# A change to a kernel

A Trainium2 kernel in raw Bass. Each change is traced through the code before it is run; then its result is given, and at the end why.

## The inputs

From the reference program:

~~~python
D_MODEL = 1024
BATCH = 1
SEQ = 256
DEPTH = 2
N_A_LAYERS = DEPTH // 2
N_B_LAYERS = DEPTH - N_A_LAYERS
A_CHUNK = 128
A_GROUPS = 8
A_WIDTH = 2 * D_MODEL
A_GROUP_DIM = A_WIDTH // A_GROUPS
B_HEADS = 16
B_HEAD_DIM = D_MODEL // B_HEADS
B_BLOCK = 256
B_TOPK = 3
B_QCHUNK = 32
N_EXPERTS = 64
TOP_K = 8
N_GROUPS = 8
TOPK_GROUPS = 4
EXPERT_DIM = 256
SHARED_DIM = 256
ROUTED_SCALE = 2.5
MOE_ROW_BLOCK = 128
RMS_EPS = 1e-6
LN_EPS = 1e-5
NEG_INF = -1e30
POOL_GROUPS = 4
POOL_GROUP_DIM = 128
POOL_WIDTH = POOL_GROUPS * POOL_GROUP_DIM
POOL_WINDOWS = (2, 4, 8, 16)
LRU_HEADS = 10
LRU_HEAD_DIM = 128
LRU_WIDTH = LRU_HEADS * LRU_HEAD_DIM
CONV_WIDTH = 4
LRU_C = 8.0
D_FF = 2816
EPS = 1e-6
IN_WIDTH = POOL_WIDTH + 2 * LRU_WIDTH + 2 * D_MODEL
_drawn_inputs = setup_inputs
def setup_inputs(seed=0):
    out = dict(first_inputs(seed))
    for name, value in second_inputs(seed + 1).items():
        if name != "x":
            out[name + "_2"] = value
    return out
def setup_inputs(seed=0):
    import zlib
    import numpy as np
    out = dict(_drawn_inputs(seed))
    spreads = {}
    factors = {'norm_mix': 8.0,
     'norm_ffn': 2.809,
     'a_b_in': 8.0,
     'a_ln_g': 8.0,
     'a_ln_b': 8.0,
     'a_b_s': 8.0,
     'kv_norm': 8.0,
     'kv_ada_b': 8.0,
     'norm_ffn1_2': 4.689,
     'norm_mix_2': 3.841,
     'pool_b_2': 54.765,
     'conv_b_2': 3.251,
     'lru_b_a_2': 48.228,
     'lru_b_x_2': 24.067,
     'norm_ffn2_2': 5.632,
     'final_norm_2': 8.777}
    for name, (base, spread) in spreads.items():
        noise = np.random.default_rng([zlib.crc32(name.encode()), seed]).standard_normal(out[name].shape)
        drawn = base * np.exp(spread * noise) if base else spread * noise
        out[name] = __import__('jax').numpy.asarray(drawn.astype(out[name].dtype))
    for name, factor in factors.items():
        out[name] = (out[name] * factor).astype(out[name].dtype)
    return out
~~~

## The kernel

This version passes the check below. Parts that the changes do not touch are left out, as marked.

~~~python
import math
from contextlib import ExitStack
import concourse.bass as bass
from concourse import mybir
F32 = mybir.dt.float32
F32R = mybir.dt.float32r
U32 = mybir.dt.uint32
ALU = mybir.AluOpType
ACT = mybir.ActivationFunctionType
AX = mybir.AxisListType
P = 128
D = 1024
K = D // P
S = 256
# ... lines 15 to 23 left out
DH = 64
PAIRS = HEADS // 2
KEYS = 3 * P
SLOTS = 64
OVER = 32
GONE_RANK = 1000
BASE_RING = 3
LATES = (32, 4)
# ... lines 32 to 37 stand in the diff
PADC = CONV - 1
LAYERS = 2
UNIT = 2048
RING = 4
# ... lines 42 to 48 left out
VECTORS = [0, 1, 2, 3, 4, 6, 7, 12, 13, 8, 9, 10, 5, 11]
FILLS = {"ada_first": (0, 2), "ada_gm": (2, 3), "ada_ffn": (3, 5)}
GAINED = ["gm", "at"]
HALF = 512
# ... lines 53 to 87 left out
class Books:
    def __init__(self):
        self.n = {}
        self.at = {}
    def book(self, what, key, count=1):
        self.at[what, key] = self.n.get(what, 0)
        self.n[what] = self.at[what, key] + count
    def own(self, bk, key, count=1):
        self.book(bk, key, count)
        self.book("own" + bk, key, count)
    def pair(self, key, count, own=True):
        book = self.own if own else self.book
        book("G", key, (count + 1) // 2)
        book("U", key, count // 2)
    def norm(self, n):
        for bk in "GUBM":
            self.own(bk, "norm_" + NORMS[n])
    def row(self, key):
        for bk in "MB":
            self.own(bk, "row_" + key)
    def swiglu(self, key, groups):
        self.book("unit", key, 3 * groups)
# ... lines 110 to 115 stand in the diff
    b.norm(0)
    b.own("B", "ws")
    b.own("M", "ws")
    b.book("unit", "gm", GM_UNITS)
    b.book("down", "gm", CHUNK_GROUPS)
    b.own("M", "ada_gm")
    b.row("gm")
    b.own("M", "ada_ffn")
    b.pair("gm_in", 16, own=False)
    b.pair("sv", CHUNK_GROUPS)
    for m in range(2):
# ... lines 127 to 133 left out
        for p in range(NP):
            if p // 2 + 1 < BATCHES:
                b.own("U", f"{key}g{p // 2 + 1}_{2 * (p % 2) + 1}")
            b.own("U", f"{key}down{p}")
        b.own("B", key + "pairs", NP)
        if m == 0:
            b.norm(2)
            b.book("unit", "at", 16)
            b.book("down", "at", 4)
            b.pair("qkv", 12, own=False)
            for bk, count in (("G", PAIRS), ("U", PAIRS), ("B", PAIRS // 2), ("M", PAIRS // 2)):
                b.own(bk, "heads", count)
            b.row("at")
    for l in range(LAYERS):
# ... lines 148 to 160 stand in the diff
        b.norm(7 + 3 * l)
        b.swiglu(f"ffn2_{l}", FF_UNITS)
    return b
def swiglu_order(groups):
    order = [("gate", 0), ("up", 0)]
    for n in range(1, groups):
        order += [("gate", n), ("up", n), ("down", n - 1)]
    return order + [("down", groups - 1)]
# ... lines 169 to 175 left out
def build(nc, A, out):
    b = book_all()
    with ExitStack() as ctx:
# ... lines 179 to 183 left out
        def over(name, home, at, shape, dt=F32):
            return nc.alloc_sbuf_tensor_at(name, shape, dt, offset=place[home] + 4 * at)
        def sem(name):
            return ctx.enter_context(nc.semaphore(name))
# ... lines 188 to 208 left out
        before = sb("before", [P, P])
# ... lines 210 to 230 left out
        poolb = sb("poolb", [P, LAYERS, 4])
        pools = sb("pools", [P, LAYERS, 4])
# ... lines 233 to 238 left out
        bank = {
            "Y": ctx.enter_context(nc.psum_tensor("Y", [P, TT, D], F32)),
            "G": ctx.enter_context(nc.psum_tensor("G", [P, 2, S], F32)),
            "U": ctx.enter_context(nc.psum_tensor("U", [P, 2, S], F32)),
            "B": ctx.enter_context(nc.psum_tensor("B", [P, 2, S], F32)),
            "M": ctx.enter_context(nc.psum_tensor("M", [P, 2, S], F32)),
        }
        Y = bank["Y"]
# ... lines 247 to 308 left out
        vconv = area(2592, LH, S)
        gl = area(5152, LH, S)
        ra = area(7712, LH, S)
        ia = area(10272, LH, S)
# ... lines 313 to 316 left out
        gpool = h[:].rearrange("p k s -> p (k s)").rearrange("p (t d) -> p t d", t=TT)
        glru = area(13888, TT, D)
        wa = area(13888, LH, P)
        wx = area(15168, LH, P)
        poolw = sb("poolw", [P, 4, P])
        late_row = poolw[:].rearrange("p a n -> p (a n)")
        mixed = area(12832, 4, S)
# ... lines 324 to 331 left out
        def ring_pairs(m):
            r0 = (b.at["unit", f"moe{m}"] + 3 + FIRST) % RING
            ends = [(max((a - r0) % RING, (a + 1 - r0) % RING), a) for a in (0, 2)]
            return [(a, end) for end, a in sorted(ends)]
        def base_wide(m):
            return [spare[:, 0:2, :]] + [wide[:, a:a + 2, :] for a, _ in ring_pairs(m)]
        base_down = [spare[:, 2, :], spare[:, 3, :], wide[:, RING, :]]
        over_down = wide[:, RING + 1, :]
# ... lines 340 to 345 stand in the diff
        hi_ready = sem("hi_ready")
        lo_ready = sem("lo_ready")
        unit_done = sem("unit_done")
        ada_step = sem("ada_step")
# ... lines 350 to 353 left out
        late_in = [sem(f"late_in{i}") for i in range(2)]
        rows_round = sem("rows_round")
        rows_ready = sem("rows_ready")
# ... lines 357 to 362 stand in the diff
        drained = {n: sem("drained" + n) for n in "YGUBM"}
        x_in = sem("x_in")
        c_in = sem("c_in")
# ... lines 366 to 369 left out
        lru_in = sem("lru_in")
# ... lines 371 to 403 left out
        pooled_ready = sem("pooled_ready")
        conv_ready = sem("conv_ready")
        decay_ready = sem("decay_ready")
# ... lines 407 to 409 left out
        act_step = sem("act_step")
        var_ready = sem("var_ready")
        std_ready = sem("std_ready")
        square_ready = sem("square_ready")
# ... lines 414 to 421 stand in the diff
            return at % RING, turn * (16 * PER_TURN // RING) + 16 * (at // RING + 1)
        def wait_done(eng, n, turn=0):
            eng.wait_ge(unit_done, turn * PER_TURN + (n + 1))
        def wait_full(eng, bk, key, i=0):
            eng.wait_ge(filled[bk], i + (b.at["own" + bk, key] + 1))
        def wait_pair_full(eng, key, f):
            wait_full(eng, pair_bank(f), key, f // 2)
        def wait_drained(eng, bk, key, i=0):
            eng.wait_ge(drained[bk], i + (b.at[bk, key] + 1))
        def wait_pair_drained(eng, key, f):
            wait_drained(eng, pair_bank(f), key, f // 2)
        def wait_free(eng, bk, key, i=0):
            n = i + b.at[bk, key]
            if not (isinstance(n, int) and n == 0):
                eng.wait_ge(drained[bk], n)
        def wait_pair_free(eng, key, f):
            wait_free(eng, pair_bank(f), key, f // 2)
# ... lines 439 to 452 left out
        for at, name in ((2, "norm_ffn"), (5, "norm_ffn1_2"), (7, "norm_mix_2"), (9, "norm_ffn2_2")):
# ... lines 454 to 479 left out
        def _(eng):
# ... lines 481 to 504 left out
            def load(src, wide, n=None, turn=0):
# ... lines 506 to 516 left out
                slot, _ = arrival(n)
                dst = ring[:, slot, :]
                eng.dma_start(view_a(dst) if wide == K else view_b(dst), src).then_inc(landed[slot], 16)
# ... lines 520 to 522 left out
            def swiglu(groups, gate, up, down, gate0=None, up0=None, down0=None):
                part = {"gate": (gate, K), "up": (up, K), "down": (down, 2)}
                first = {"gate": gate0 or gate, "up": up0 or up, "down": down0 or down}
# ... lines 526 to 680 left out
        def _(eng):
            rounded = [0]
            def next_hi(count=1, turn=0):
                for _ in range(count):
                    n = rounded[0]
                    rounded[0] += 1
                    if n >= b.n["unit"]:
                        continue
                    slot, landing = arrival(n, turn)
                    eng.wait_ge(landed[slot], landing)
                    if n >= SPLIT:
                        eng.wait_ge(unit_done, turn * PER_TURN + (n - SPLIT + 1))
                    eng.activation(part_hi[:, n % SPLIT, :], ring[:, slot, :], ACT.Copy).then_inc(hi_ready, 1)
# ... lines 694 to 718 left out
            def experts(m):
# ... lines 720 to 737 left out
                for p in range(NP):
# ... lines 739 to 741 left out
                    if m == 0 and p - 1 in COLUMN_PAIRS:
                        wait_drained(eng, "M", f"{key}ada{COLUMN_PAIRS[p - 1]}")
                        for half in range(2):
                            rows = slice(DH * half, DH * half + DH)
# ... lines 746 to 774 left out
            for dst, src in early:
                eng.dma_start(dst, src, allow_slow_non_contiguous=True).then_inc(early_in, 16)
            for dst, src in gm:
                eng.dma_start(dst, src).then_inc(gm_in, 16)
# ... lines 779 to 787 left out
            for f in range(16):
# ... lines 789 to 793 left out
                if f < 8:
                    eng.activation(vtok[:, :, f * W:(f + 1) * W], bank[bk][:], ACT.Gelu_apprx_tanh)\
                       .then_inc(drained[bk], 1)
                else:
# ... lines 798 to 801 left out
                    eng.activation(ut[:, 2 * g + 1, :], bank[bk][:, 1, :], ACT.Gelu_apprx_tanh,
                                   bias=bias_u[:, g, 1:2]).then_inc(drained[bk], 1)
                next_hi()
            next_hi(CHUNK_GROUPS - 1)
            for m in range(2):
# ... lines 807 to 810 left out
                eng.activation(score, bank["M"][:, 0, 0:TT * E].rearrange("p (t e) -> p t e", t=TT), ACT.Sigmoid)\
                   .then_inc(drained["M"], 1)
# ... lines 813 to 817 left out
                eng.activation(silu, bank["G"][:], ACT.Silu).then_inc(drained["G"], 1)
                experts(m)
                next_hi(2)
                if m == 0:
# ... lines 822 to 830 left out
                    for q, bk in enumerate("GUBM"):
# ... lines 832 to 835 left out
                        o.then_inc(drained[bk], 1)
# ... lines 837 to 846 left out
                    for f in range(12):
                        bk = pair_bank(f)
                        wait_done(eng, b.at["unit", "at"] + f)
                        dst = (qt_, kt_)[f // 4][:, 2 * (f % 4):2 * (f % 4) + 2, :] if f < 8 \
                            else va[:, :, (f - 8) * W:(f - 7) * W]
                        eng.activation(dst, bank[bk][:], ACT.Copy).then_inc(drained[bk], 1)
# ... lines 853 to 855 left out
                    def turned(pair):
                        for head, bk in enumerate("GU"):
                            wait_full(eng, bk, "heads", pair)
                            eng.activation(pt[:, pair % 2, head, :], bank[bk][:].rearrange("p a s -> p (a s)")[:, 0:KEYS],
                                           ACT.Copy).then_inc(drained[bk], 1)
                    def heads_out(pair):
                        bk = "BM"[pair % 2]
                        wait_full(eng, bk, "heads", pair // 2)
                        eng.activation(ot[:, pair, :], bank[bk][:, 0, :], ACT.Copy).then_inc(drained[bk], 1)
# ... lines 865 to 874 left out
                    next_hi(3)
            norm_squares(4)
            for l in range(LAYERS):
                norm_squares(5 + 3 * l)
                norm_out(5 + 3 * l, [(h, gains[:, 5 + l], None)])
                next_hi()
                eng.dma_start(wa, A["lru_w_a_2"][l].rearrange("a d e -> d a e")).then_inc(lru_in, 16)
                eng.dma_start(wx, A["lru_w_x_2"][l].rearrange("a d e -> d a e")).then_inc(lru_in, 16)
                eng.dma_start(poolw[:], A["pool_w_2"][l].rearrange("a d e -> d a e")).then_inc(lru_in, 16)
                swiglu(f"ffn1_{l}", FF_UNITS)
# ... lines 885 to 893 stand in the diff
                        g = 2 * (f - 2)
                        eng.activation(u_lru[:, g:g + 2, PADC:], bank[bk][:], ACT.Copy).then_inc(drained[bk], 1)
                    else:
# ... lines 897 to 902 stand in the diff
                    eng.activation(ra[:, hd, :], bank[bk][:, 0, :], ACT.Sigmoid, bias=ba[:, l, hd:hd + 1])\
# ... lines 904 to 931 stand in the diff
                norm_out(7 + 3 * l, [(h, gains[:, 9 + l], None)])
                next_hi()
                swiglu(f"ffn2_{l}", FF_UNITS)
            norm_squares(11)
        @block.tensor
        def _(eng):
            mm = eng.matmul
            def wait_unit(n, turn=0):
                eng.wait_ge(lo_ready, turn * PER_TURN + (n + 1))
                return part_hi[:, n % SPLIT, :], part_lo[:, n % SPLIT, :]
            def exact(out, w, x, start, stop, **more):
                mm(out, lhsT=w[0], rhs=x[0], start=start, stop=False, **more)
                mm(out, lhsT=w[0], rhs=x[1], start=False, stop=False, **more)
                return mm(out, lhsT=w[1], rhs=x[0], start=False, stop=stop, **more)
            def up_matmuls(parts, bk, stride2, ready=None, h_parts=(h_hi, h_lo)):
                hi, lo = h_parts
                u = [view_a(p) for p in parts]
                for c in range(2):
                    cs = slice(c, None, 2) if stride2 else slice(c * P, (c + 1) * P)
                    for k in range(K):
                        if ready is not None and c == 0:
                            eng.wait_ge(h_ready, ready + k // 2 + 1)
                        last = exact(bank[bk][:, c, :], [v[:, k, cs] for v in u], (hi[:, k, :], lo[:, k, :]),
                                     k == 0, k == K - 1)
                last.then_inc(unit_done, 1)
            def rows_matmuls(parts, bk, bias=None, ready=None, h_parts=(h_hi, h_lo)):
                hi, lo = h_parts
                u = [view_a(p) for p in parts]
                for t in range(TT):
                    ts = slice(t * P, (t + 1) * P)
                    if bias is not None:
                        mm(bank[bk][:, t, :], lhsT=ones[0:1, :], rhs=bias, start=True, stop=False)
                    for k in range(K):
                        if ready is not None and t == 0:
                            eng.wait_ge(h_ready, ready + k // 2 + 1)
# ... lines 967 to 982 stand in the diff
                return lambda c: (rows_hi[:, n % 2, c, :], rows_lo[:, n % 2, c, :])
            def h_rows(q):
                return lambda c: (h_hi[:, 2 * q + c, :], h_lo[:, 2 * q + c, :])
            def norm_turn(n):
                i = TURNED.index(n)
                for t in range(TT):
                    eng.wait_ge(diag_ready, TT * i + t + 1)
                    for k in range(K):
                        bk = "GUBM"[k // 2]
                        if t == 0 and k % 2 == 0:
                            wait_free(eng, bk, "norm_" + NORMS[n])
                        o = mm(bank[bk][:, k % 2, t * P:(t + 1) * P], lhsT=x[:, t, k::K], rhs=diag[:, t, :], start=True,
                               stop=True)
                        if t == 1 and k % 2:
                            o.then_inc(filled[bk], 1)
            def swiglu(key, groups, ready):
                unit0 = b.at["unit", key]
                def up_part(n, turn=0, rdy=None):
                    for q, bk in enumerate("GU"):
                        parts = wait_unit(unit0 + max(3 * n - 1, 0) + q, turn)
                        wait_free(eng, bk, key, turn * GROUPS_PER_TURN + n)
                        up_matmuls(parts, bk, True, rdy if q == 0 else None)
                def down_part(n, turn=0, end=False):
                    parts = wait_unit(unit0 + 3 * n + 4 - end * 2, turn)
# ... lines 1007 to 1019 left out
            def experts(m, ready):
# ... lines 1021 to 1043 left out
                def shared_down(rows, parts, n):
                    t, half = n // 2, n % 2
                    ts, hs = slice(t * P, (t + 1) * P), slice(half * HALF, (half + 1) * HALF)
                    u = [view_b(v) for v in parts]
                    for c in range(2):
                        hi, lo = rows(c)
# ... lines 1050 to 1052 left out
                def ranks():
# ... lines 1054 to 1062 left out
                    last.then_inc(filled["M"], 1)
                def blocks_before():
                    wait_drained(eng, "M", key + "rank")
                    wait_free(eng, "M", key + "prefix")
                    mm(Mf[0:E, 0, 0:1], lhsT=before[0:E, 0:E], rhs=count[:, 2:3], start=True, stop=True)\
                        .then_inc(filled["M"], 1)
                def turn_tables():
# ... lines 1070 to 1074 left out
                    last.then_inc(filled["M"], 1)
                def over_tables():
# ... lines 1077 to 1079 left out
                    for t in range(TT):
                        ts = slice(t * P, (t + 1) * P)
# ... lines 1082 to 1086 left out
                    mm(Mf[:, 0, 4 * OVER:5 * OVER], lhsT=expert_row[:], rhs=pick[:, 1, :], start=True, stop=True,
                       skip_group_check=True).then_inc(filled["M"], 1)
# ... lines 1089 to 1105 left out
                def up(p, ks):
# ... lines 1107 to 1110 left out
                    for k in ks:
                        for tile in range(2):
                            rows = slice(SLOTS * tile, SLOTS * (tile + 1))
# ... lines 1114 to 1124 left out
                def down(p):
                    wait_drained(eng, "M", f"{key}T{p}")
                    u = [landed_down(p, tile) for tile in range(2)]
                    for half, bk in enumerate("UB"):
                        wait_free(eng, "U", f"{key}down{p}") if half == 0 else wait_free(eng, "B", pairs, p)
                        for c in range(2):
                            for tile in range(2):
                                rows = slice(SLOTS * tile, SLOTS * (tile + 1))
# ... lines 1133 to 1137 left out
                def scatter(p, t, half):
                    wait_drained(eng, "B", pairs, p)
                    hs = slice(half * HALF, (half + 1) * HALF)
# ... lines 1141 to 1145 left out
                def gain_row_half(half):
                    eng.wait_ge(late_step, 2 * (LATE_FIRST[m] + LATES[m] - FIRST))
                    wait_free(eng, "M", f"{key}row{half}")
                    part = share(VECTORS.index(5 + 6 * m))[:, half * HALF:(half + 1) * HALF]
# ... lines 1150 to 1165 left out
                for f in range(4):
                    gather(0, f)
                    if f == 0:
                        rows = split_rows(b.at["down", key])
# ... lines 1170 to 1231 left out
            def sv(g):
# ... lines 1233 to 1239 left out
                last.then_inc(filled[bk], 1)
            for n in range(GM_UNITS):
                if n < 16:
                    parts = wait_unit(n)
# ... lines 1244 to 1248 left out
                else:
# ... lines 1250 to 1255 left out
                    down_matmuls(wait_unit(n), split_rows(g), g == 0, g == 7)
# ... lines 1257 to 1263 left out
            for m in range(2):
# ... lines 1265 to 1276 left out
                last.then_inc(filled["M"], 1)
# ... lines 1278 to 1282 left out
                def scores(pair):
                    if pair >= 2:
                        eng.wait_ge(scores_read, pair - 1)
                    for t in range(TT):
                        for head in range(2):
                            rows = slice(DH * head, DH * head + DH)
# ... lines 1289 to 1291 left out
                for f in range(12):
                    parts = wait_unit(at0 + f)
# ... lines 1294 to 1299 left out
                    if f == 7:
                        for part in (0, 4):
                            wait_pair_drained(eng, "qkv", part)
# ... lines 1303 to 1306 left out
                def turn(pair):
                    eng.wait_ge(prob_ready, pair + 1)
                    for head, bk in enumerate("GU"):
# ... lines 1310 to 1313 left out
                        last.then_inc(filled[bk], 1)
                def values(pair):
# ... lines 1316 to 1319 left out
                    for t in range(TT):
                        for head in range(2):
                            rows = slice(DH * head, DH * head + DH)
# ... lines 1323 to 1326 left out
                    last.then_inc(filled[bk], 1)
# ... lines 1328 to 1334 left out
                for q in range(4):
                    if q == 3:
                        row_fill("at")
                    down_matmuls(wait_unit(at0 + 12 + q), split_rows(b.at["down", "at"] + q), q == 0, q == 3)
            for l in range(LAYERS):
                norm_turn(5 + 3 * l)
# ... lines 1341 to 1387 stand in the diff
                swiglu(f"ffn2_{l}", FF_UNITS, 4 * (7 + 3 * l))
        @block.vector
        def _(eng):
            steps = [0]
            def link(ins):
                steps[0] += 1
                ins.then_inc(dve_step, 1)
                eng.wait_ge(dve_step, steps[0])
            def mark(ins):
                steps[0] += 1
                ins.then_inc(dve_step, 1)
                return steps[0]
            def add_share(n):
# ... lines 1401 to 1403 left out
                dst, q = share(n // 4), n % 4
# ... lines 1405 to 1417 left out
            def next_lo(count=1, turn=0, shared=True):
                for _ in range(count):
                    n = split_off[0]
                    split_off[0] += 1
                    if n >= b.n["unit"]:
                        continue
                    slot, _ = arrival(n)
                    eng.wait_ge(hi_ready, turn * PER_TURN + (n + 1))
                    eng.tensor_tensor(part_lo[:, n % SPLIT, :], ring[:, slot, :], part_hi[:, n % SPLIT, :].bitcast(F32),
                                      ALU.subtract).then_inc(lo_ready, 1)
                    if shared and n < 2 * ADA_MORE and n % 2 == 0:
                        add_share(ADA_FIRST + n // 2)
            def split(src, n, read=None, turn=0):
                if read is not None:
                    wait_done(eng, read, turn)
                hi = rows_hi[:, n % 2]
                eng.tensor_copy(hi, src).then_inc(rows_round, 1)
                eng.wait_ge(rows_round, turn * GROUPS_PER_TURN + (n + 1))
                eng.tensor_tensor(rows_lo[:, n % 2], src, hi.bitcast(F32), ALU.subtract).then_inc(rows_ready, 1)
            def split_h(src, key, hi=h_hi, lo=h_lo):
                halves = []
                for q, bk in enumerate("GUBM"):
                    part = slice(2 * q, 2 * q + 2)
# ... lines 1441 to 1448 left out
            def lo_h(src, q, halves, hi, lo):
                part = slice(2 * q, 2 * q + 2)
                eng.wait_ge(dve_step, halves[q])
# ... lines 1452 to 1463 left out
            def update(last_unit, gain, row=None):
                if row is not None:
                    for half, bk in enumerate("MB"):
                        wait_full(eng, bk, "row_" + row)
                        eng.tensor_copy(gain_row[:, half * HALF:(half + 1) * HALF], bank[bk][:].rearrange("p a s -> p (a s)"))\
                           .then_inc(drained[bk], 1)
                    for bk in "MB":
                        wait_drained(eng, bk, "row_" + row)
                wait_done(eng, last_unit)
# ... lines 1473 to 1479 left out
                if row is not None:
                    for t in range(TT):
                        eng.wait_ge(dve_step, scaled[t])
                        eng.tensor_tensor(x[:, t, :], x[:, t, :], scaled_y[:, t, :], ALU.add).then_inc(x_ready, 1)
            def hidden_group(key, n, turn=0):
# ... lines 1485 to 1488 left out
                eng.wait_ge(rows_ready, i4 + (b.at["down", key] + n))
                eng.tensor_tensor(hidden, silu, bank["U"][:], ALU.mult).then_inc(drained["U"], 1)
# ... lines 1491 to 1502 left out
            def add_late(n):
                dst, q = share(n // 4), n % 4
# ... lines 1505 to 1540 left out
                    eng.tensor_copy(count[:, 3:4], Mf[0:E, 0, 0:1]).then_inc(drained["M"], 1)
# ... lines 1542 to 1552 left out
                    eng.tensor_copy(wt[:], Mf[0:E, 1, :]).then_inc(drained["M"], 1)
# ... lines 1554 to 1584 left out
                    eng.tensor_copy(late_row, Mf[:].rearrange("p a s -> p (a s)")).then_inc(drained["M"], 1)
# ... lines 1586 to 1665 left out
                    o = eng.tensor_tensor(ada[:, v * K:z * K], bank["M"][:, 0, v * K:z * K], adab[:, v * K:z * K], ALU.add)
# ... lines 1667 to 1739 left out
            for m in range(2):
# ... lines 1741 to 1750 left out
                eng.wait_ge(dve_step, s)
# ... lines 1752 to 1773 left out
                def maxima(pair):
# ... lines 1775 to 1782 left out
                    eng.wait_ge(dve_step, s)
                    eng.tensor_scalar(nmax[:, q, 4:8], nmax[:, q, 0:4], -1.0, None, ALU.mult).then_inc(nmax_ready, 1)
                def normalise(pair):
# ... lines 1786 to 1788 left out
                    for t in range(TT):
                        part = prob[:, q, :, spans[t]]
# ... lines 1791 to 1827 left out
            next_lo()
            for l in range(LAYERS):
                norm_scale(5 + 3 * l)
                split_h(h, "norm_" + NORMS[5 + 3 * l])
                next_lo()
                hidden_group(f"ffn1_{l}", 0)
                swiglu(f"ffn1_{l}", FF_UNITS)
                update(b.at["unit", f"ffn1_{l}"] + 3 * FF_UNITS - 1, 0.5)
                norm_scale(6 + 3 * l)
                split_h(h, "norm_" + NORMS[6 + 3 * l])
                next_lo()
# ... lines 1839 to 1845 stand in the diff
                for n in range(4):
                    dst = pl1 if n % 2 == 0 else pl2
                    w = 1 << n
                    link(eng.tensor_tensor(dst[:, n:4, PADP:], src[:, n:4, PADP:], src[:, n:4, PADP - w:PADP + S - w], ALU.add))
                    src = dst
                for g in range(4):
# ... lines 1852 to 1855 left out
                    link(eng.tensor_scalar(buf[:, g, PADP + w - 1:], buf[:, g, PADP + w - 1:], 1.0 / w, None, ALU.mult))
                    o = eng.tensor_tensor(pools_of(g), pools_of(g), pl0[:, g, PADP:], ALU.subtract)
                o.then_inc(pooled_ready, 1)
                next_lo(2)
# ... lines 1860 to 1866 stand in the diff
                    for j in range(CONV - 1):
                        o = eng.scalar_tensor_tensor(out=v, in0=u_lru[:, hd, j:j + S], scalar=convw[:, l, j, hd:hd + 1], in1=v,
                                                     op0=ALU.mult, op1=ALU.add)
# ... lines 1870 to 1923 stand in the diff
                    split(bank[bk][:], down + 7 + q, unit + 25 + q)
                    if q:
                        next_lo(3 if q == 1 else 1)
                update(b.at["unit", f"mix_{l}"] + 30, 1.0)
                norm_scale(7 + 3 * l)
                split_h(h, "norm_" + NORMS[7 + 3 * l])
                next_lo()
# ... lines 1931 to 1961 left out
~~~

## The check

Each version is built for the chip and then run in the instruction-level simulator with its race detector on. The run must end, and the outputs must be finite and agree with the reference within bounds. A version can fail by a data race, a semaphore race, a deadlock, NaN or inf, wrong values, a read of memory that it has not written, or a refusal by the build. The simulator fills memory that was never written with NaN and refuses most reads of bytes that still belong to an earlier tile.

## Change 1, to the kernel above

~~~diff
--- before.py
+++ after.py
@@ -32,6 +32,7 @@
 FF_UNITS = 2816 // W
 POOL_UNITS = 512 // W
 LRU_UNITS = 1280 // W
+IN_UNITS, IN_FIRST = 12, 9
 LH = 10
 CONV = 4
 PADP = 8
@@ -110,6 +111,8 @@
         self.book("down", key, groups)
         self.book("G", key, groups)
         self.book("U", key, groups)
+def pair_bank(f):
+    return "GU"[f % 2]
 def book_all():
     b = Books()
     b.own("M", "ada_first")
@@ -148,13 +151,19 @@
         b.norm(5 + 3 * l)
         b.swiglu(f"ffn1_{l}", FF_UNITS)
         b.norm(6 + 3 * l)
-        b.book("unit", f"mix_{l}", 12 + 8 + 2 + 5 + 4)
+        b.book("unit", f"mix_{l}", IN_UNITS + 8 + POOL_UNITS + LRU_UNITS + 4)
         b.book("down", f"mix_{l}", 2 + 5 + 4)
-        b.pair(f"in_{l}", 12, own=False)
+        b.pair(f"in_{l}", IN_FIRST, own=False)
+        for bk in "MB":
+            b.own(bk, f"pool_{l}")
         b.pair(f"gates_{l}", LH)
-        b.own("M", f"pool_{l}", 2)
-        for part in ("gp", "gl", "yp", "yl"):
-            b.book("Y", f"{part}_{l}")
+        for f in range(IN_FIRST, IN_UNITS):
+            b.book(pair_bank(f), f"in_{l}_{f}")
+        b.book("Y", f"gl_{l}")
+        b.book("half", f"lru_{l}")
+        for bk in "GUBM":
+            b.book(bk, f"gp_{l}")
+            b.book(bk, f"yp_{l}")
         for bk in "GUBM":
             b.book("own" + bk, f"turned_{l}")
             b.book(bk, f"turned_{l}", 0)
@@ -340,6 +349,8 @@
         over_wide = [wide[:, RING + 2 + 2 * i:RING + 4 + 2 * i, :] for i in range(2)]
         def quarter(v, j):
             return v[:, j // 2, (j % 2) * HALF:(j % 2 + 1) * HALF]
+        def spread(j):
+            return bank["GUBM"[j]][:].rearrange("p a s -> p (a s)")
         def pools_of(g):
             return (pl1 if g % 2 == 0 else pl2)[:, g, PADP:]
         landed = [sem(f"landed{i}") for i in range(RING)]
@@ -357,6 +368,7 @@
         coef_ready = sem("coef_ready")
         diag_ready = sem("diag_ready")
         sum_ready = sem("sum_ready")
+        half_done = sem("half_done")
         gain_ready = sem("gain_ready")
         final_in = sem("final_in")
         filled = {n: sem("filled" + n) for n in "GUBM"}
@@ -414,8 +426,6 @@
         root_ready = sem("root_ready")
         dve_step = sem("dve_step")
         block = ctx.enter_context(nc.Block())
-        def pair_bank(f):
-            return "GU"[f % 2]
         order = arrivals()
         def arrival(n, turn=0):
             at = order.index(("unit", n)) if n < GM_UNITS else n + FIRST
@@ -885,9 +895,10 @@
                 norm_squares(6 + 3 * l)
                 norm_out(6 + 3 * l, [(h, gains[:, 7 + l], None)])
                 next_hi()
-                for f in range(12):
+                unit = b.at["unit", f"mix_{l}"]
+                def projected(f):
                     bk = pair_bank(f)
-                    wait_done(eng, b.at["unit", f"mix_{l}"] + f)
+                    wait_done(eng, unit + f)
                     if f < 2:
                         eng.activation(pl0[:, 2 * f:2 * f + 2, PADP:], bank[bk][:], ACT.Copy).then_inc(drained[bk], 1)
                     elif f < 7:
@@ -897,6 +908,8 @@
                         g = 2 * (f - 7)
                         eng.activation(gl[:, g:g + 2, :], bank[bk][:], ACT.Gelu_apprx_tanh).then_inc(drained[bk], 1)
                     next_hi()
+                for f in range(IN_FIRST):
+                    projected(f)
                 for hd in range(LH):
                     bk = pair_bank(hd)
                     wait_pair_full(eng, f"gates_{l}", hd)
@@ -904,28 +917,33 @@
                        .then_inc(act_step, 1)
                     eng.activation(ia[:, hd, :], bank[bk][:, 1, :], ACT.Sigmoid, bias=bx[:, l, hd:hd + 1])\
                        .then_inc(drained[bk], 1)
-                next_hi()
+                projected(IN_FIRST)
                 eng.wait_ge(act_step, LH * (2 * l + 1))
                 eng.wait_ge(soft_c, 1)
                 for hd in range(LH):
                     eng.activation(tl[:, hd, :], ra[:, hd, :], ACT.Tanh, scale=sp[:, 0, l, hd:hd + 1])\
                        .then_inc(act_step, 1)
-                next_hi()
+                for f in range(IN_FIRST + 1, IN_UNITS):
+                    projected(f)
                 eng.wait_ge(act_step, LH * (2 * l + 2))
                 for hd in range(LH):
                     last = eng.activation(ra[:, hd, :], ra[:, hd, :], ACT.Exp, scale=sp[:, 1, l, hd:hd + 1])
                 last.then_inc(decay_ready, 1)
-                next_hi(2)
-                for part, dst in enumerate((gpool, glru)):
-                    wait_done(eng, b.at["unit", f"mix_{l}"] + 12 + 4 * part + 3)
-                    for j in range(4):
-                        last = eng.activation(quarter(dst, j), quarter(Y, j), ACT.Sigmoid)
-                    last.then_inc(drained["Y"], 1)
-                    if part == 0:
+                for q in range(4):
+                    wait_done(eng, unit + IN_UNITS + q)
+                    next_hi()
+                for j, bk in enumerate("GUBM"):
+                    eng.activation(quarter(gpool, j), spread(j), ACT.Sigmoid).then_inc(drained[bk], 1)
+                for q in range(4):
+                    wait_done(eng, unit + IN_UNITS + 4 + q)
+                    next_hi()
+                    if q == 1:
                         eng.wait_ge(square_ready, l + 1)
                         eng.activation(tl, tl, ACT.Sqrt).then_inc(root_ready, 1)
-                    next_hi(4)
-                next_hi(2 + 5 + 4 - 4 - 1)
+                for j in range(4):
+                    last = eng.activation(quarter(glru, j), quarter(Y, j), ACT.Sigmoid)
+                last.then_inc(drained["Y"], 1)
+                next_hi(POOL_UNITS + LRU_UNITS + 4 - 1)
                 norm_squares(7 + 3 * l)
                 if l == LAYERS - 1:
                     eng.dma_start(final_row, A["final_norm_2"].partition_broadcast(P)).then_inc(final_in, 16)
@@ -967,16 +985,18 @@
                         last = exact(bank[bk][:, t, :], (hi[:, k, ts], lo[:, k, ts]), [v[:, k, :] for v in u],
                                      bias is None and k == 0, k == K - 1)
                 last.then_inc(unit_done, 1)
-            def down_matmuls(parts, rows, first, end):
+            def down_matmuls(parts, rows, first, end, to=None, halves=False):
                 u = [view_b(p) for p in parts]
                 for t in range(TT):
                     ts = slice(t * P, (t + 1) * P)
                     for half in range(2):
                         hs = slice(half * HALF, (half + 1) * HALF)
+                        o = Y[:, t, hs] if to is None else to(2 * t + half)
                         for c in range(2):
                             hi, lo = rows(c)
-                            last = exact(Y[:, t, hs], (hi[:, ts], lo[:, ts]), [v[:, c, hs] for v in u], first and c == 0,
-                                         end and c == 1)
+                            last = exact(o, (hi[:, ts], lo[:, ts]), [v[:, c, hs] for v in u], first and c == 0, end and c == 1)
+                    if halves and t == 0:
+                        last.then_inc(half_done, 1)
                 last.then_inc(unit_done, 1)
             def split_rows(n, turn=0):
                 eng.wait_ge(rows_ready, turn * GROUPS_PER_TURN + (n + 1))
@@ -1341,47 +1361,53 @@
                 swiglu(f"ffn1_{l}", FF_UNITS, 4 * (5 + 3 * l))
                 norm_turn(6 + 3 * l)
                 unit = b.at["unit", f"mix_{l}"]
-                for f in range(12):
+                for f in range(IN_UNITS):
                     parts = wait_unit(unit + f)
-                    wait_pair_free(eng, f"in_{l}", f)
+                    if f < IN_FIRST:
+                        wait_pair_free(eng, f"in_{l}", f)
+                    else:
+                        wait_free(eng, pair_bank(f), f"in_{l}_{f}")
                     up_matmuls(parts, pair_bank(f), False, 4 * (6 + 3 * l) if f == 0 else None)
-                eng.wait_ge(lru_in, 48 * (l + 1))
-                for f in range(2):
-                    wait_free(eng, "M", f"pool_{l}", f)
-                    eng.wait_ge(pooled_ready, l + 1)
-                    for c in range(2):
-                        g = 2 * f + c
-                        last = mm(bank["M"][:, c, :], lhsT=poolw[:, g, :], rhs=pools_of(g), start=True, stop=True)
-                    last.then_inc(filled["M"], 1)
-                for hd in range(LH):
-                    bk = pair_bank(hd)
-                    eng.wait_ge(conv_ready, LH * l + hd + 1)
-                    wait_pair_free(eng, f"gates_{l}", hd)
-                    mm(bank[bk][:, 0, :], lhsT=wa[:, hd, :], rhs=vconv[:, hd, :], start=True, stop=True)
-                    mm(bank[bk][:, 1, :], lhsT=wx[:, hd, :], rhs=vconv[:, hd, :], start=True, stop=True)\
-                        .then_inc(filled[bk], 1)
-                for part in range(2):
-                    if part:
-                        wait_drained(eng, "Y", f"gp_{l}")
-                    for q in range(4):
-                        down_matmuls(wait_unit(unit + 12 + 4 * part + q), h_rows(q), q == 0, q == 3)
+                    if f == IN_FIRST - 1:
+                        eng.wait_ge(lru_in, 48 * (l + 1))
+                        eng.wait_ge(pooled_ready, l + 1)
+                        for n, bk in enumerate("MB"):
+                            wait_free(eng, bk, f"pool_{l}")
+                            for c in range(2):
+                                g = 2 * n + c
+                                last = mm(bank[bk][:, c, :], lhsT=poolw[:, g, :], rhs=pools_of(g), start=True, stop=True)
+                            last.then_inc(filled[bk], 1)
+                        for hd in range(LH):
+                            bk = pair_bank(hd)
+                            eng.wait_ge(conv_ready, LH * l + hd + 1)
+                            wait_pair_free(eng, f"gates_{l}", hd)
+                            mm(bank[bk][:, 0, :], lhsT=wa[:, hd, :], rhs=vconv[:, hd, :], start=True, stop=True)
+                            mm(bank[bk][:, 1, :], lhsT=wx[:, hd, :], rhs=vconv[:, hd, :], start=True, stop=True)\
+                                .then_inc(filled[bk], 1)
+                for bk in "GUBM":
+                    wait_free(eng, bk, f"gp_{l}")
+                for q in range(4):
+                    down_matmuls(wait_unit(unit + 12 + q), h_rows(q), q == 0, q == 3, spread)
+                for q in range(4):
+                    down_matmuls(wait_unit(unit + 16 + q), h_rows(q), q == 0, q == 3)
+                down = b.at["down", f"mix_{l}"]
+                for bk in "GUBM":
+                    wait_free(eng, bk, f"yp_{l}")
+                for q in range(POOL_UNITS):
+                    down_matmuls(wait_unit(unit + 20 + q), split_rows(down + q), q == 0, q == POOL_UNITS - 1, spread)
                 wait_drained(eng, "Y", f"gl_{l}")
-                down = b.at["down", f"mix_{l}"]
-                for q in range(POOL_UNITS):
-                    down_matmuls(wait_unit(unit + 20 + q), split_rows(down + q), q == 0, q == POOL_UNITS - 1)
-                wait_drained(eng, "Y", f"yp_{l}")
                 for q in range(LRU_UNITS):
-                    down_matmuls(wait_unit(unit + 22 + q), split_rows(down + 2 + q), q == 0, q == LRU_UNITS - 1)
+                    down_matmuls(wait_unit(unit + 22 + q), split_rows(down + 2 + q), q == 0, q == LRU_UNITS - 1,
+                                 halves=q == LRU_UNITS - 1)
                 for t in range(TT):
                     eng.wait_ge(sum_ready, TT * l + t + 1)
                     for k in range(K):
                         bk = "GUBM"[k // 2]
                         if t == 0 and k % 2 == 0:
-                            wait_free(eng, bk, f"turned_{l}")
+                            wait_drained(eng, bk, f"yp_{l}")
                         o = eng.transpose(bank[bk][:, k % 2, t * P:(t + 1) * P], gpool[:, t, k::K], ident[:])
                         if t == 1 and k % 2:
                             o.then_inc(filled[bk], 1)
-                wait_drained(eng, "Y", f"yl_{l}")
                 for q in range(4):
                     down_matmuls(wait_unit(unit + 27 + q), split_rows(down + 7 + q), q == 0, q == 3)
                 norm_turn(7 + 3 * l)
@@ -1839,7 +1865,7 @@
                 for buf in (pl0, pl1, pl2):
                     link(eng.memset(buf[:, :, 0:PADP], 0.0))
                 link(eng.memset(u_lru[:, :, 0:PADC], 0.0))
-                next_lo(2)
+                next_lo()
                 for f in range(2):
                     wait_pair_drained(eng, f"in_{l}", f)
                 src = pl0
@@ -1860,7 +1886,6 @@
                 for hd in range(LH):
                     if hd % 2 == 0:
                         wait_pair_drained(eng, f"in_{l}", 2 + hd // 2)
-                        next_lo()
                     v = vconv[:, hd, :]
                     link(eng.tensor_scalar(v, u_lru[:, hd, PADC:], convw[:, l, CONV - 1, hd:hd + 1], convb[:, l, hd:hd + 1],
                                            ALU.mult, ALU.add))
@@ -1870,54 +1895,69 @@
                         if j < CONV - 2:
                             link(o)
                     o.then_inc(conv_ready, 1)
-                next_lo(3)
+                    if hd % 2:
+                        next_lo()
                 unit, down = b.at["unit", f"mix_{l}"], b.at["down", f"mix_{l}"]
-                for f in range(2):
-                    wait_full(eng, "M", f"pool_{l}", f)
+                for n, bk in enumerate("MB"):
+                    wait_full(eng, bk, f"pool_{l}")
                     for c in range(2):
-                        g = 2 * f + c
-                        o = eng.tensor_scalar(mixed[:, g, :], bank["M"][:, c, :], poolb[:, l, g:g + 1], pools[:, l, g:g + 1],
+                        g = 2 * n + c
+                        o = eng.tensor_scalar(mixed[:, g, :], bank[bk][:, c, :], poolb[:, l, g:g + 1], pools[:, l, g:g + 1],
                                               ALU.add, ALU.mult)
-                    o.then_inc(drained["M"], 1)
-                    wait_drained(eng, "M", f"pool_{l}", f)
-                    split(mixed[:, 2 * f:2 * f + 2, :], down + f)
+                    o.then_inc(drained[bk], 1)
+                    wait_drained(eng, bk, f"pool_{l}")
+                    split(mixed[:, 2 * n:2 * n + 2, :], down + n)
+                next_lo()
+                for hd in range(LH):
+                    wait_pair_drained(eng, f"gates_{l}", hd)
+                link(eng.tensor_tensor(ia, ia, vconv, ALU.mult))
                 next_lo(2)
-                eng.wait_ge(decay_ready, l + 1)
-                link(eng.tensor_tensor(ia, ia, vconv, ALU.mult))
+                eng.wait_ge(act_step, LH * (2 * l + 2))
                 link(eng.tensor_scalar(vconv, tl, 1.0, None, ALU.add))
-                next_lo()
-                link(eng.reciprocal(vconv, vconv))
+                for hd in range(0, LH, 2):
+                    s = mark(eng.reciprocal(vconv[:, hd:hd + 2, :], vconv[:, hd:hd + 2, :]))
+                    if hd:
+                        next_lo()
+                eng.wait_ge(dve_step, s)
                 eng.scalar_tensor_tensor(out=tl, in0=tl, scalar=2.0, in1=vconv, op0=ALU.mult, op1=ALU.mult)\
                    .then_inc(square_ready, 1)
                 next_lo()
+                eng.wait_ge(decay_ready, l + 1)
                 eng.wait_ge(root_ready, l + 1)
                 link(eng.tensor_tensor(ia, ia, tl, ALU.mult))
+                next_lo()
                 for hd in range(LH):
-                    if hd in (0, LH // 2):
+                    if hd == LH // 2:
                         next_lo()
                     s = mark(eng.tensor_tensor_scan(vconv[:, hd, :], ra[:, hd, :], ia[:, hd, :], 0.0, ALU.mult, ALU.add))
                 eng.wait_ge(dve_step, s)
-                for f in range(5):
-                    wait_pair_drained(eng, f"in_{l}", 7 + f)
+                for f in range(7, IN_UNITS):
+                    if f < IN_FIRST:
+                        wait_pair_drained(eng, f"in_{l}", f)
+                    else:
+                        wait_drained(eng, pair_bank(f), f"in_{l}_{f}")
                 link(eng.tensor_tensor(gl, gl, vconv, ALU.mult))
-                next_lo(2)
-                def gated(dst, last_unit):
-                    wait_done(eng, last_unit)
-                    for j in range(4):
-                        o = eng.tensor_tensor(quarter(dst, j), quarter(dst, j), quarter(Y, j), ALU.mult)
-                    o.then_inc(drained["Y"], 1)
-                wait_drained(eng, "Y", f"gl_{l}")
+                next_lo(3)
                 split(gl[:, 0:2, :], down + 2, unit + 20)
                 next_lo()
-                gated(gpool, unit + 21)
                 split(gl[:, 2:4, :], down + 3, unit + 21)
+                for j, bk in enumerate("GUBM"):
+                    wait_drained(eng, bk, f"gp_{l}")
+                    eng.tensor_tensor(quarter(gpool, j), quarter(gpool, j), spread(j), ALU.mult).then_inc(drained[bk], 1)
                 next_lo()
                 for q in range(2, LRU_UNITS):
                     split(gl[:, 2 * q:2 * q + 2, :], down + 2 + q, unit + 22 + q - 2)
                     next_lo()
-                gated(glru, unit + 26)
-                wait_drained(eng, "Y", f"yl_{l}")
+                wait_drained(eng, "Y", f"gl_{l}")
+                for bk in "GUBM":
+                    wait_drained(eng, bk, f"yp_{l}")
+                eng.wait_ge(half_done, b.at["half", f"lru_{l}"] + 1)
                 for t in range(TT):
+                    if t:
+                        wait_done(eng, unit + 26)
+                    for j in (2 * t, 2 * t + 1):
+                        s = mark(eng.tensor_tensor(quarter(glru, j), quarter(glru, j), quarter(Y, j), ALU.mult))
+                    eng.wait_ge(dve_step, s)
                     eng.tensor_tensor(gpool[:, t, :], gpool[:, t, :], glru[:, t, :], ALU.add).then_inc(sum_ready, 1)
                 for q, bk in enumerate("GUBM"):
                     wait_full(eng, bk, f"turned_{l}")
~~~

### Trace

1. The hunks in order.
 - Constants: `IN_UNITS, IN_FIRST = 12, 9`.
 - `pair_bank` moves to module level.
 - Books: the unit count becomes 12+8+POOL_UNITS+LRU_UNITS+4; `in_l` books 9; `pool_l` is owned on M and B, one each; `gates_l`; single bookings `in_l_9..11`; Y books only `gl_l`; `half`; `gp_l` and `yp_l` on GUBM.
 - `spread(j)`: bank j of GUBM as 512 columns.
 - Semaphore `half_done`.
 - ScalarE: projections 9..11 move after the gates, the pool gate reads GUBM, and `next_hi` calls are spread.
 - TensorE: `down_matmuls` gains `to` and `halves`; the mix is reordered.
 - VectorE: `next_lo` is spread, the pool reads M and B, and `gpool` and `glru` are gated differently.

2. Counts. POOL_UNITS = 512 // W and LRU_UNITS = 1280 // W. The old literals 2 and 5 and `W`-wide pairs of 128 give W = 256, so 12+8+2+5+4 = 31, as before, and units 0..30. The last unit is `mix + 30`, which `update` waits for. `b.at["half", "lru_l"] + 1` is l+1; `half_done` rises once per layer, on the last LRU unit at t == 0. This agrees.

3. Bookings on G and U against drains, taking G as base g0 and U as u0. `in` 0..8: G 5 (f=0,2,4,6,8), U 4. `gates`: 5 each (G f 0,2,..; U). Then `in_9` on U, `in_10` on G, `in_11` on U. G: 5+5+1 = 11; U: 4+5+2 = 11. Then `gp`, `yp`, one each. ScalarE drains: `projected(0..8)` gives G 5, U 4; gates 5 each; `projected(9)` U, 10 G, 11 U; then `gp`.
 Is `gp` drained once or twice? ScalarE does `eng.activation(quarter(gpool, j), spread(j), ACT.Sigmoid).then_inc(drained[bk], 1)`, one. VectorE drains `yp` once. `turned_l` books drains of 0 under `book(bk, ..., 0)` and only own. In the old code the `turned` drain count was likewise 0, so its reader does not bump `drained`, and `norm_7`'s `wait_free` has the count through `yp`. The next write into GUBM after turning is norm_turn(7), ordered by the later split and `wait_unit` chain: norm_squares(7) follows `update`, which waits unit 30, whose rows came from the turned banks. That closes.

4. M and B: `pool_l` drains once each on VectorE. Were M and B own counts consistent? Old M was own 2, now 1 and 1. `filled["M"]` and `filled["B"]` rise once each in the pool matmuls. Order of books in B and M: norm_6, pool, gp, yp, turned. Matmul order is the same. The own counts on G and U: `gates` 5 each, matching fills; the `in` ones are not own and use `unit_done`.

5. Does TensorE wait in the loop at f == 8 for something VectorE can deliver? VectorE needs `in` 0..6 drained for pool and conv; the ones are units 0..6, already issued. Units: TensorE consumes 0..8 before gates. `conv_ready` for hd needs VectorE's `next_lo` inside the loop: after hd odd, five `next_lo`. VectorE lo stream per layer: after split_h, `next_lo()`. Absolute positions are shown by totals. Old VectorE calls: after memsets 2, after pool 2, conv 5, then 3, after mixed 2, then 1,1,2 (hd 0 and 5), 2,1,1, three in the q loop (q=2..4), then q=1: 3, q=2: 1, q=3: 1. Sum 2+2+5+3+2+1+1+2+2+1+1+3+5 = 30. New: 1+2+5+1+2+4 (hd 2,4,6,8)+1+1+1+3+1+1+3+5 = 31? Counting: memset 1 →1; pool 2 →3; conv 5 →8; mixed 1 →9; after ia 2 →11; reciprocals 4 →15; square 1 →16; after ia*tl 1 →17; scan 1 →18; gl 3 →21; split 1 →22; gate 1 →23; loop 3 →26; turned 5 →31. Old recount: 2,4,9,12,14, `next_lo()` after tl+1 15, after square 16, scan 2 →18, gl 2 →20, 21, 22, loop 25, turned 30. These differ by one.

6. The old recount is checked against removed lines. The diff's removed ones: `next_lo(2)`→`next_lo()`; the loop's `next_lo()`; `next_lo(3)`; the kept context `next_lo(2)` after the splits; removed `next_lo()` after tl+1; kept `next_lo()` after square; the scan pair; `next_lo(2)` → `next_lo(3)`. In the tail, `split(gl[:, 0:2])`, then context `next_lo()`, `gated`, then `split(gl[:, 2:4])`, context `next_lo()`, then the loop. So old 30: 2+2+5+3+2+1+1+2+2+1+1+3+5 = 30, with the preceding `next_lo()` 31 per mix. New: 31+1 = 32.7. The effect of the surplus. ScalarE per mix: old 1+12+1+1+2+4+4+6 = 31; new 1+12+4+4+(2+5+4-1) = 31. Books: 31. So `next_hi` stays level and `next_lo` gains one unit per layer. With leads L (VectorE) and H (ScalarE) on entry to the mix, VectorE's last `next_lo` at q = 3 now asks `hi_ready` for mix unit 31+L, and ScalarE has issued only to 30+H when it enters `norm_squares(7)`. That call depends on the `x` that `update` writes, and `update` stands behind the `next_lo` on VectorE. With H = L neither moves. In layer 1 the gap is two. L is at least 1, since the old code waited for unit 26 with 26+L units issued. H, and SPLIT behind it, are set in left-out lines.

8. Does anything earlier in the mix stall? Before `root_ready`, VectorE has issued 17+L; ScalarE's Sqrt stands behind `wait_done(eng, unit + IN_UNITS + 4 + q)` at q = 1, unit 17, which needs 18. L ≥ 1 closes it. Before the gates, 10+L units against units 0..8 is enough.

9. Early read of Y. `half_done` rises on the last matmul of t = 0; the Trainium skill's TensorE page says matmuls complete in program order. VectorE reads quarters 0 and 1 (banks of t = 0) while TensorE writes the two banks of t = 1, which are separate; quarters 2 and 3 follow `wait_done(eng, unit + 26)`. This closes.

10. GUBM. `spread(j)` is 512 fp32, exactly one bank. The pool output waits `wait_free(..., yp)`, which covers the sigmoid's drain; its VectorE reader follows `split(..., unit + 21)`; the transposes wait for `yp` drained and `sum_ready`. Closed.

11. Moved vector work. `ia *= vconv` follows all ten gate drains, so both gate matmuls have read `vconv`. `vconv = tl + 1` follows `act_step` 10(2l+2), the Tanh results. The scan waits for `decay_ready` and `root_ready`. `gl` at f = 9..11 waits `wait_drained(eng, pair_bank(f), ...)`. All ordered.

12. Row buffers. `split(gl[:, 0:2])` waits unit 20, the user of down+0; `split(gl[:, 2:4])` waits unit 21. Slots match by parity.

13. Weighing. Memory orders close, the half read of Y being the boldest and closed by `half_done`. What remains is the uneven stream: 32 low halves against 31 high halves per mix. If the two engines enter the mix with the same lead, the last `next_lo` before `update` never gets its `hi_ready`; a ScalarE lead at least two greater would absorb it, and the left-out lines decide that. The forecast is a hang, held with moderate confidence.

Verdict before the run: it deadlocks (chance of passing: 42 in 100).

### Result

The version deadlocked.

~~~text
DeadlockException: Deadlock detected!
simulate(): machine quiescent with 29 timeline(s) still parked — deadlock:
  core 0 I-17205: parked on SemWait { wait: SyncWait { sync_type: semaphore, id: 117, ant_name: Some("diag_ready"), wait_mode: sem_ge_imm, wait_value: Some(13), wait_reg: None }, receive_overhead_ns: 12 }
  core 0 I-24832: parked on SemWait { wait: SyncWait { sync_type: semaphore, id: 104, ant_name: Some("hi_ready"), wait_mode: sem_ge_imm, wait_value: Some(113), wait_reg: None }, receive_overhead_ns: 7 }
  core 0 I-25744: parked on SemWait { wait: SyncWait { sync_type: semaphore, id: 96, ant_name: Some("barrier_Pool_Activation_PE_DVE_SP_gather"), wait_mode: sem_ge_imm, wait_value: Some(4), wait_reg: None }, receive_overhead_ns: 8 }
[cut]
~~~

## Trying a fix

Step 6 found it: 32 `next_lo` calls stand against 31 `next_hi` calls per mix. `hi_ready` 113 is likely the surplus VectorE request; TensorE's `diag_ready` 13 likely waits behind it. Taking one from the changed `next_lo(3)` restores 31. The message is cut.

~~~diff
--- before.py
+++ after.py
@@ -1938,5 +1938,5 @@
                         wait_drained(eng, pair_bank(f), f"in_{l}_{f}")
                 link(eng.tensor_tensor(gl, gl, vconv, ALU.mult))
-                next_lo(3)
+                next_lo(2)
                 split(gl[:, 0:2, :], down + 2, unit + 20)
                 next_lo()
~~~

The low halves fall to 31 per mix in both layers, so the last `next_lo` asks for a unit that ScalarE rounds before `norm_squares(7 + 3 * l)`. After the `gl` product the running count equals the old kernel's, so the row splits that follow keep its lead. A race or a stall later in the run, hidden by this deadlock, remains possible but less likely than a pass. Chance of passing: 88 in 100.

The patched version passed the check.

The run bears out the recount: with 31 low halves per mix the check passes; the patched version was not run on a chip. The patch cures the fault. It takes out one of the three requests in the changed `next_lo(3)`; the bank order, the half read of Y and the rest of the spreading stay. A call in the reciprocal loop is another place, untested. That the parked waits belong to these engines, and that `norm_squares` waits for `update`, rests on left-out lines, as "likely" says. The forecast for the patch also rests on them: it takes ScalarE's lead on entry to the mix to be no smaller than VectorE's. The 32 and 31 named above count halves, not calls, since `next_lo(3)` is one call for three.

## Why change 1 failed

The rule comes from the code: each engine passes its waits in program order, so a request for a high half must not stand in front of work that ScalarE needs before it rounds that half. Before the change, 31 halves on each side per mix kept the two streams level. A chip would hang too (not run): the Trainium skill's page on hangs names an unsatisfiable set of semaphore waits as a usual cause.

The trace in hindsight. The forecast of a hang was right. Steps 5 and 6 decided it, and their counts hold; the text "32.7" is 32 followed by the joined number of step 7, whose cycle through `update` is the real one.

The 10+L of step 8 is what VectorE has issued when it waits for the drains of the gates. Of these, only 1+1+2+5 = 9, so 9+L, can serve units 0..8, since the next call stands behind the pool matmuls, which follow unit 8. Units 0..8 need 9, so the conclusion stands.

Step 7 left open whether ScalarE enters the mix with a larger lead. The deadlock, and the pass once a single low half was taken out, show that no such lead absorbed the surplus. The "gap of two" in layer 1 was likely never reached. The closures for Y, the banks and the row buffers agree with the patched version, which keeps those lines and passes.

To carry over. When a change spreads paired stream calls such as `next_hi` and `next_lo` over a reordered section, total the units asked for on both engines against the units booked, and test the last call before the point where one engine waits for the other.
